# Mamba layer: new PSUM homes for the first B/C projections and the Strassen-style product accumulators, and a new SBUF tag for the cumulative-sum staging tile

A Trainium2 kernel in Tile, reviewed for correctness before it was run.

## The reference

~~~python
import jax, jax.numpy as jnp
from jax import lax
import numpy as np
D_MODEL = 2048
BATCH = 1
SEQ = 512
DEPTH = 1
CHUNK = 64
N_MIXERS = 2
EPS = 1e-6
SSM_EXPAND = 2
D_INNER = SSM_EXPAND * D_MODEL
SSM_HEADDIM = 64
SSM_HEADS = D_INNER // SSM_HEADDIM
SSM_GROUPS = 8
SSM_HEADS_PER_GROUP = SSM_HEADS // SSM_GROUPS
SSM_STATE = 128
SSM_CONV = 4
SSD_CHUNK = CHUNK
CONV_DIM = D_INNER + 2 * SSM_GROUPS * SSM_STATE
SSM_IN = D_INNER + CONV_DIM + SSM_HEADS
DT_MIN = 1e-3
DT_MAX = 1e-1
POOL_EXPAND = 2
D_POOL = POOL_EXPAND * D_MODEL
POOL_WINDOWS = (2, 4, 8, 16)
POOL_GROUPS = len(POOL_WINDOWS)
POOL_GROUP_DIM = D_POOL // POOL_GROUPS
kernel_name = "hybrid_ssd_multiscale_pool_trunk"
def rmsnorm(x, g):
    xf = x.astype(jnp.float32)
    y = xf * lax.rsqrt(jnp.mean(xf * xf, axis=-1, keepdims=True) + EPS)
    return (y * g.astype(jnp.float32)).astype(x.dtype)
def causal_depthwise_conv(x, w, b):
    k_taps = w.shape[0]
    length = x.shape[1]
    xp = jnp.pad(x, ((0, 0), (k_taps - 1, 0), (0, 0)))
    y = b
    for k in range(k_taps):
        y = y + xp[:, k:k + length] * w[k]
    return y
def ssd_chunked_scan(xdt, a_dt, bm, cm):
    bsz, length, g, r, p = xdt.shape
    n = bm.shape[-1]
    n_chunks = length // SSD_CHUNK
    def to_chunks(t):
        t = t.reshape((bsz, n_chunks, SSD_CHUNK) + t.shape[2:])
        return jnp.moveaxis(t, 1, 0)
    mask = jnp.tril(jnp.ones((SSD_CHUNK, SSD_CHUNK), dtype=bool))[None, :, :, None, None]
    def step(state, inp):
        xc, ac, bc, cc = inp
        cs = jnp.cumsum(ac, axis=1)
        seg = cs[:, :, None] - cs[:, None, :]
        decay = jnp.exp(jnp.where(mask, seg, -jnp.inf))
        cb = jnp.einsum("blgn,bsgn->blsg", cc, bc)
        y_diag = jnp.einsum("blsg,blsgr,bsgrp->blgrp", cb, decay, xc)
        y_off = jnp.einsum("blgn,bgrpn,blgr->blgrp", cc, state, jnp.exp(cs))
        last = cs[:, -1]
        w_in = jnp.exp(last[:, None] - cs)
        new_state = state * jnp.exp(last)[..., None, None] + jnp.einsum(
            "bsgn,bsgr,bsgrp->bgrpn", bc, w_in, xc)
        return new_state, y_diag + y_off
    state0 = jnp.zeros((bsz, g, r, p, n), jnp.float32)
    _, ys = lax.scan(step, state0, (to_chunks(xdt), to_chunks(a_dt), to_chunks(bm), to_chunks(cm)))
    return jnp.moveaxis(ys, 0, 1).reshape(bsz, length, g, r, p)
def ssm_mixer(h, w_in, conv_w, conv_b, dt_bias, a_log, d_skip, norm_g, w_out):
    bsz, length, _ = h.shape
    g, r, p, n = SSM_GROUPS, SSM_HEADS_PER_GROUP, SSM_HEADDIM, SSM_STATE
    proj = h @ w_in
    z = proj[..., :D_INNER]
    xbc = proj[..., D_INNER:D_INNER + CONV_DIM]
    dt = proj[..., D_INNER + CONV_DIM:]
    xbc = jax.nn.silu(causal_depthwise_conv(xbc, conv_w, conv_b)).astype(jnp.float32)
    xs = xbc[..., :D_INNER].reshape(bsz, length, g, r, p)
    bm = xbc[..., D_INNER:D_INNER + g * n].reshape(bsz, length, g, n)
    cm = xbc[..., D_INNER + g * n:].reshape(bsz, length, g, n)
    dt = jax.nn.softplus(dt.astype(jnp.float32) + dt_bias.astype(jnp.float32))
    dt = dt.reshape(bsz, length, g, r)
    a = -jnp.exp(a_log.astype(jnp.float32)).reshape(g, r)
    y = ssd_chunked_scan(xs * dt[..., None], dt * a, bm, cm)
    y = y + d_skip.astype(jnp.float32).reshape(g, r, 1) * xs
    y = y.reshape(bsz, length, D_INNER) * jax.nn.silu(z.astype(jnp.float32))
    y = rmsnorm(y, norm_g)
    return y.astype(h.dtype) @ w_out
def pool_mixer(h, w_in, w_group, scale, w_out):
    bsz, length, _ = h.shape
    proj = h @ w_in
    u = proj[..., :D_POOL].astype(jnp.float32).reshape(bsz, length, POOL_GROUPS, POOL_GROUP_DIM)
    gate = proj[..., D_POOL:].astype(jnp.float32)
    cs = jnp.cumsum(u, axis=1)
    pos = jnp.arange(1, length + 1, dtype=jnp.int32)
    means = []
    for gi, win in enumerate(POOL_WINDOWS):
        c = cs[:, :, gi]
        shifted = jnp.pad(c, ((0, 0), (win, 0), (0, 0)))[:, :length]
        cnt = jnp.minimum(pos, win).astype(jnp.float32)[None, :, None]
        means.append((c - shifted) / cnt)
    mixed = jnp.stack(means, axis=2) - u
    mixed = jnp.einsum("blgc,gcd->blgd", mixed, w_group.astype(jnp.float32))
    mixed = mixed.reshape(bsz, length, D_POOL) * scale.astype(jnp.float32)
    y = mixed * jax.nn.silu(gate)
    return y.astype(h.dtype) @ w_out
def setup_inputs(seed: int = 0) -> dict:
    key = jax.random.key(seed)
    ks = jax.random.split(key, 20)
    n_a = (DEPTH + N_MIXERS - 1) // N_MIXERS
    n_b = DEPTH // N_MIXERS
    f32 = jnp.float32
    x = jax.random.normal(ks[0], (BATCH, SEQ, D_MODEL), f32)
    ln_g = 1.0 + 0.05 * jax.random.normal(ks[1], (DEPTH, D_MODEL), f32)
    final_g = 1.0 + 0.05 * jax.random.normal(ks[2], (D_MODEL,), f32)
    ssm_w_in = jax.random.normal(ks[3], (n_a, D_MODEL, SSM_IN), f32) * D_MODEL ** -0.5
    ssm_conv_w = jax.random.normal(ks[4], (n_a, SSM_CONV, CONV_DIM), f32) * SSM_CONV ** -0.5
    ssm_conv_b = 0.01 * jax.random.normal(ks[5], (n_a, CONV_DIM), f32)
    u_dt = jax.random.uniform(ks[6], (n_a, SSM_HEADS), f32)
    dt0 = jnp.exp(u_dt * (np.log(DT_MAX) - np.log(DT_MIN)) + np.log(DT_MIN))
    ssm_dt_bias = dt0 + jnp.log(-jnp.expm1(-dt0))
    ssm_a_log = jnp.log(jax.random.uniform(ks[7], (n_a, SSM_HEADS), f32, 1.0, 16.0))
    ssm_d = 1.0 + 0.1 * jax.random.normal(ks[8], (n_a, SSM_HEADS), f32)
    ssm_norm_g = 1.0 + 0.05 * jax.random.normal(ks[9], (n_a, D_INNER), f32)
    ssm_w_out = jax.random.normal(ks[10], (n_a, D_INNER, D_MODEL), f32) * D_INNER ** -0.5
    pool_w_in = jax.random.normal(ks[11], (n_b, D_MODEL, 2 * D_POOL), f32) * D_MODEL ** -0.5
    pool_w_group = jax.random.normal(ks[12], (n_b, POOL_GROUPS, POOL_GROUP_DIM, POOL_GROUP_DIM), f32) * POOL_GROUP_DIM ** -0.5
    pool_scale = 1.0 + 0.1 * jax.random.normal(ks[13], (n_b, D_POOL), f32)
    pool_w_out = jax.random.normal(ks[14], (n_b, D_POOL, D_MODEL), f32) * D_POOL ** -0.5
    return {"x": x, "ln_g": ln_g, "final_g": final_g,
            "ssm_w_in": ssm_w_in, "ssm_conv_w": ssm_conv_w, "ssm_conv_b": ssm_conv_b,
            "ssm_dt_bias": ssm_dt_bias, "ssm_a_log": ssm_a_log, "ssm_d": ssm_d,
            "ssm_norm_g": ssm_norm_g, "ssm_w_out": ssm_w_out,
            "pool_w_in": pool_w_in, "pool_w_group": pool_w_group,
            "pool_scale": pool_scale, "pool_w_out": pool_w_out}
def reference(x, ln_g, final_g, ssm_w_in, ssm_conv_w, ssm_conv_b, ssm_dt_bias, ssm_a_log,
              ssm_d, ssm_norm_g, ssm_w_out, pool_w_in, pool_w_group, pool_scale, pool_w_out):
    for i in range(DEPTH):
        j = i // N_MIXERS
        hn = rmsnorm(x, ln_g[i])
        if i % N_MIXERS == 0:
            x = x + ssm_mixer(hn, ssm_w_in[j], ssm_conv_w[j], ssm_conv_b[j], ssm_dt_bias[j],
                              ssm_a_log[j], ssm_d[j], ssm_norm_g[j], ssm_w_out[j])
        else:
            x = x + pool_mixer(hn, pool_w_in[j], pool_w_group[j], pool_scale[j], pool_w_out[j])
    return rmsnorm(x, final_g)
_drawn_inputs = setup_inputs
def setup_inputs(seed=0):
    import zlib
    import numpy as np
    out = dict(_drawn_inputs(seed))
    spreads = {}
    factors = {'ssm_conv_b': 5.767}
    for name, (base, spread) in spreads.items():
        noise = np.random.default_rng([zlib.crc32(name.encode()), seed]).standard_normal(out[name].shape)
        drawn = base * np.exp(spread * noise) if base else spread * noise
        out[name] = __import__('jax').numpy.asarray(drawn.astype(out[name].dtype))
    for name, factor in factors.items():
        out[name] = (out[name] * factor).astype(out[name].dtype)
    return out
~~~

## The kernel before

This version deadlocked:

~~~text
DeadlockException: Deadlock detected!
Tile xd_822 (needed by I-823, InstTensorCopy from kernel.py::298) is waiting for a slot of tag 'xd' (without tag= or offset=, a tile's tag is its name) of pool 'ssd' (bufs=1); all of that tag's slots are held by xd_801.
If the tiles on a line above must be live at the same time, raise bufs= for their tag or give some of them another tag.
  line 734, in kernel: with tile.TileContext(nc) as tc:
~~~

~~~python
from contextlib import ExitStack
import numpy as np
import concourse.bass as bass
import concourse.tile as tile
from concourse import mybir
from concourse._compat import with_exitstack
from concourse.masks import make_identity
F32 = mybir.dt.float32
F32R = mybir.dt.float32r
AF = mybir.ActivationFunctionType
ALU = mybir.AluOpType
MANUAL = {mybir.EngineType.PE, mybir.EngineType.SP, mybir.EngineType.Pool}
P = 128
L = 512
DM = 2048
KT = DM // P
DI = 4096
G = 8
H = 64
HD = 64
NC = L // P
UPG = 4
NU = G * UPG
EPS = 1e-6
KH = KT // 2
LH = L // 2
@with_exitstack
def mamba_layer(ctx: ExitStack, tc: tile.TileContext, d: dict, out: bass.AP):
    nc = tc.nc
    V, S, T, Q = nc.vector, nc.scalar, nc.tensor, nc.gpsimd
    sl = slice(None)
    ctx.enter_context(tc.manual_schedule(engines=MANUAL))
    const = ctx.enter_context(tc.tile_pool(name="const", bufs=1))
    wp = ctx.enter_context(tc.tile_pool(name="wp", bufs=3))
    dram = ctx.enter_context(tc.tile_pool(name="dram", bufs=1, space=bass.MemoryType.DRAM))
    def psum(name, bufs):
        return tc.tile_pool(name=name, bufs=bufs, space=bass.MemoryType.PSUM)
    ps_mm = ctx.enter_context(psum("ps_mm", 2))
    ph1 = ExitStack()
    sp = ph1.enter_context(tc.tile_pool(name="ssd", bufs=1))
    phx = ExitStack()
    xp = phx.enter_context(tc.tile_pool(name="xhat", bufs=1, side="right"))
    ps_q = ph1.enter_context(psum("ps_q", 1))
    ps_tr = ph1.enter_context(psum("ps_tr", 2))
    ps_yd = ph1.enter_context(psum("ps_yd", 1))
    ps_yo = ph1.enter_context(psum("ps_yo", 1))
    lng = const.tile([P, KT], F32, name="lng")
    S.dma_start(lng, d["lng"])
    one = const.tile([P, 1], F32, name="one")
    V.memset(one, 1.0)
    S.activation(one, one, AF.Identity)
    par = const.tile([P, 48 * 5 + 2 * NU], F32, name="par")
    convw = par[:, 0:192].rearrange("p (t k) -> p t k", k=4)
    convb = par[:, 192:240]
    dskip = par[:, 240:240 + NU]
    ng = par[:, 240 + NU:240 + 2 * NU]
    dab = const.tile([P, 2 * H], F32, name="dab")
    dtb, expa = dab[:, 0:H], dab[:, H:2 * H]
    def load_piece(src, shape, name="ra"):
        raw = wp.tile(shape, F32, name=name, bufs=2 if name == "ra" else 1)
        nc.sync.dma_start(raw, src)
        return raw
    def split_piece(raw, shape, pool, names=("hi", "lo"), bufs=None):
        hi = pool.tile(shape, F32R, name=names[0], bufs=bufs)
        lo = pool.tile(shape, F32R, name=names[1], bufs=bufs)
        S.copy(out=hi, in_=raw)
        V.tensor_tensor(out=lo, in0=raw, in1=hi, op=ALU.subtract)
        return hi, lo
    def rsqrt_small(dst, ssq, pool, n, width, tag, bufs=1):
        v = pool.tile([P, width], F32, name=f"{tag}_v", bufs=bufs)
        V.tensor_scalar(out=v, in0=ssq, scalar1=1.0 / n, scalar2=EPS, op0=ALU.mult, op1=ALU.add)
        r = pool.tile([P, width], F32, name=f"{tag}_r", bufs=bufs)
        S.activation(r, v, AF.Sqrt)
        V.reciprocal(r, r)
        t = pool.tile([P, width], F32, name=f"{tag}_t", bufs=bufs)
        V.tensor_tensor(out=t, in0=r, in1=r, op=ALU.mult)
        V.tensor_tensor(out=t, in0=t, in1=v, op=ALU.mult)
        V.tensor_scalar(out=t, in0=t, scalar1=-0.5, scalar2=1.5, op0=ALU.mult, op1=ALU.add)
        V.tensor_tensor(out=dst, in0=r, in1=t, op=ALU.mult)
    yscr = [dram.tile([P, UPG, L], F32, name=f"yscr{g}") for g in range(G)]
    cscr = dram.tile([H, L], F32, name="cscr")
    escr = dram.tile([H, 2 * P], F32, name="escr")
    NPL = 8
    seq = [(("B", 0), ("C", 0))]
    for u in range(NU):
        if u % UPG == 2 and u + 2 < NU:
            seq.append((("B", u // UPG + 1), ("C", u // UPG + 1)))
        seq.append((("x", u), ("z", u)))
    plain = [s for pair in (seq[0], seq[1], seq[2], seq[3]) for s in pair]
    quads = seq[NPL // 2:]
    tile_of = {"z": 0, "x": 32, "B": 64, "C": 72}
    QS = 28
    at = {s: i * KT for i, s in enumerate(plain)}
    for i, pair in enumerate(quads):
        for s in pair:
            at[s] = NPL * KT + i * QS
    END = NPL * KT + len(quads) * QS
    WSH = [P, 8, P]
    OSH = [P, 2, L]
    blocks = [[0], [1]] + [[p, p + 1] for p in range(2, 16, 2)]
    wo_order = [(p, s) for blk in blocks[:-1] for s in range(4) for p in blk]
    def wo_src(p, s):
        return d["wo"][p // 2, s, :, p % 2 * 2:p % 2 * 2 + 2, :]
    pieces = {}
    opieces = {}
    rtag = ("ra", "ra", "rb", "rc")
    def w_half(s, half):
        kind, i = s
        return d["wi"][tile_of[kind] + i, :, half * 8:half * 8 + 8, :]
    def get_piece(n):
        if n < 2 * NPL and n not in pieces:
            pieces[n] = split_piece(load_piece(w_half(plain[n // 2], n % 2), WSH, rtag[n % 4]), WSH, wp)
    def get_out(n, name="ra"):
        if n < len(wo_order) and n not in opieces:
            opieces[n] = split_piece(load_piece(wo_src(*wo_order[n]), OSH, name), OSH, op if n % 4 == 3 else wp)
    xh = xp.tile([P, KT, L], F32R, name="xh")
    xl = xp.tile([P, KT, L], F32R, name="xl")
    SSH = [P, 4, LH]
    xr = sp.tile([P, L + 3], F32, name="xr")
    def load_x(k2):
        raw = xp.tile([P, 2, L], F32, name=f"s{k2}")
        n = 2 if k2 else 1
        for j in range(0, 2, n):
            nc.sync.dma_start(raw[:, j:j + n, :], d["xT"][:, 2 * k2 + j:2 * k2 + j + n, :])
        return raw
    def split_x(k2, raw):
        for j in range(2):
            k = 2 * k2 + j
            S.activation(xh[:, k, :], raw[:, j, :], AF.Identity, scale=lng[:, k:k + 1])
            V.scalar_tensor_tensor(out=xl[:, k, :], in0=raw[:, j, :], scalar=lng[:, k:k + 1],
                                   in1=xh[:, k, :].bitcast(F32), op0=ALU.mult, op1=ALU.subtract)
    sx = const.tile([P, L], F32, name="sx")
    sqs = []
    def square_x(k2, raw):
        for j in range(2):
            S.activation(raw[:, j, :], raw[:, j, :], AF.Square)
            sqs.append(raw[:, j, :])
    def add_x(k):
        if k == 0:
            V.tensor_tensor(out=sx, in0=sqs[0], in1=sqs[1], op=ALU.add)
        elif k > 1:
            V.tensor_tensor(out=sx, in0=sx, in1=sqs[k], op=ALU.add)
    def mm_k(ps, w, k8, k):
        hi, lo = w
        T.matmul(ps, hi[:, k8, :], xh[:, k, :], start=k == 0, stop=False)
        T.matmul(ps, hi[:, k8, :], xl[:, k, :], start=False, stop=False)
        T.matmul(ps, lo[:, k8, :], xh[:, k, :], start=False, stop=k == KT - 1)
    ps_bc = [ps_q.tile([P, L], F32, name=n) for n in ("S", "R")]
    w0, raws, xraw = {}, {}, {}
    def bc_raw(t, half):
        raws[t, half] = wp.tile(WSH, F32, name=rtag[2 * half + t], bufs=1 if half else 2)
        names, bufs = (("h1h", "h1l"), 1) if t and half else (("hi", "lo"), None)
        w0[t, half] = [wp.tile(WSH, F32R, name=n, bufs=bufs) for n in names]
    def bc_load(t, half, c):
        nc.sync.dma_start(raws[t, half][:, c, :], w_half(plain[t], half)[:, c, :])
    def bc_split(t, half, c):
        raw, (hi, lo) = raws[t, half], w0[t, half]
        S.copy(out=hi[:, c, :], in_=raw[:, c, :])
        V.tensor_tensor(out=lo[:, c, :], in0=raw[:, c, :], in1=hi[:, c, :], op=ALU.subtract)
    q0, q1 = slice(0, 4), slice(4, 8)
    for t in range(2):
        bc_raw(t, 0)
    bc_load(0, 0, q0)
    xraw[0] = load_x(0)
    bc_load(1, 0, q0)
    xraw[1] = load_x(1)
    bc_load(0, 0, q1)
    bc_load(1, 0, q1)
    xraw[2] = load_x(2)
    for k in range(KT):
        if k == 0:
            bc_split(0, 0, q0)
            split_x(0, xraw[0])
            bc_split(1, 0, q0)
        elif k % 2 == 0:
            split_x(k // 2, xraw[k // 2])
        if k % 2 == 0 and k:
            square_x(k // 2 - 1, xraw.pop(k // 2 - 1))
        if k == 2:
            for t in range(2):
                bc_split(t, 0, q1)
            xraw[3] = load_x(3)
        if k == 4:
            for t in range(2):
                bc_raw(t, 1)
                bc_load(t, 1, sl)
                if t == 0:
                    xraw[4] = load_x(4)
            xraw[5] = load_x(5)
        if k == 6:
            for t in range(2):
                bc_split(t, 1, q0)
            xraw[6] = load_x(6)
            xraw[7] = load_x(7)
        if k == 8:
            for t in range(2):
                bc_split(t, 1, q1)
        if k == 10:
            nc.sync.dma_start(par, d["par"])
            get_piece(4)
            nc.sync.dma_start(dab, d["dab"].partition_broadcast(P))
        if k == 12:
            get_piece(5)
        if k == KT - 1:
            square_x(KT // 2 - 1, xraw.pop(KT // 2 - 1))
        for t in range(2):
            mm_k(ps_bc[t], w0[t, k // 8], k % 8, k)
    ident = const.tile([P, P], F32, name="ident")
    make_identity(nc, ident)
    mask = const.tile([P, 3, P], F32, name="mask")
    Q.memset(mask, 1.0)
    for i in (0, 1):
        Q.affine_select(out=mask[:, i, :], in_=mask[:, i, :], compare_op=ALU.is_ge, fill=0.0, base=0,
                        pattern=[[1, P]], channel_multiplier=-1)
    tri = mask[:, 0, :]
    ones = const.tile([P, P], F32, name="ones")
    Q.memset(ones, 1.0)
    Q.memset(xr[:, 0:3], 0.0)
    rtok = const.tile([P, NC], F32, name="rtok")
    rbc = const.tile([P, L], F32, name="rbc")
    def x_norm():
        pssq = ps_tr.tile([P, L], F32, name="tr")
        for c in range(NC):
            T.matmul(pssq[:, c:c + 1], sx[:, c * P:(c + 1) * P], ones[:, 0:1], start=True, stop=True)
        rsqrt_small(rtok, pssq[:, 0:NC], const, DM, NC, "rx")
        diag = sp.tile([P, NC, P], F32, name="z", bufs=2)
        for c in range(NC):
            V.tensor_scalar(out=diag[:, c, :], in0=ident, scalar1=rtok[:, c:c + 1], scalar2=None, op0=ALU.mult)
        def rest():
            prb = ps_tr.tile([P, L], F32, name="tr")
            for c in range(NC):
                T.matmul(prb[:, c * P:(c + 1) * P], ones, diag[:, c, :], start=True, stop=True)
            V.tensor_copy(out=rbc, in_=prb)
        return rest
    dt = const.tile([P, NC, H], F32, name="dt")
    cs = const.tile([P, NC, H], F32, name="cs")
    nwl = const.tile([P, NC, H], F32, name="nwl")
    win = const.tile([P, 2, H], F32, name="win")
    dts = {}
    def dt_load():
        wd = load_piece(d["wdt"], [P, KT, HD], "rb")
        wa = [sp.tile([P, KT // 2, P], F32R, name=n) for n in ("csb", "m")]
        for i in range(2):
            c = slice(i * 8, i * 8 + 8)
            S.copy(out=wa[i][:, :, 0:H], in_=wd[:, c, :])
            V.tensor_tensor(out=wa[i][:, :, H:P], in0=wd[:, c, :], in1=wa[i][:, :, 0:H], op=ALU.subtract)
        dts["w"] = wa
    def dt_mm():
        ps = ps_tr.tile([P, L], F32, name="tr")
        for k in range(KT):
            w = dts["w"][k // 8][:, k % 8, :]
            T.matmul(ps, w, xh[:, k, :], start=k == 0, stop=False)
            T.matmul(ps, w, xl[:, k, :], start=False, stop=k == KT - 1)
        dr = sp.tile([P, L], F32, name="y", bufs=2)
        V.tensor_tensor(out=dr, in0=ps, in1=rbc, op=ALU.mult)
        dts["r"] = dr
    def dt_softplus():
        pt = ps_tr.tile([P, NC, P], F32, name="tr")
        for c in range(NC):
            T.transpose(pt[:, c, :], dts["r"][:, c * P:(c + 1) * P], ident)
        t0 = sp.tile([P, NC, H], F32, name="z", bufs=2)
        t1 = sp.tile([P, NC, H], F32, name="y", bufs=2)
        t2 = sp.tile([P, NC, H], F32, name="z", bufs=2)
        V.tensor_tensor(out=t0, in0=pt[:, :, 0:H], in1=dtb.unsqueeze(1).to_broadcast([P, NC, H]), op=ALU.add)
        V.tensor_tensor(out=t0, in0=pt[:, :, H:P], in1=t0, op=ALU.add)
        V.scalar_tensor_tensor(out=t1, in0=t0, scalar=-1.0, in1=t0, op0=ALU.mult, op1=ALU.max)
        S.activation(t1, t1, AF.Exp, scale=-1.0)
        V.tensor_scalar(out=t2, in0=t1, scalar1=2.0, scalar2=None, op0=ALU.add)
        V.reciprocal(t2, t2)
        V.tensor_tensor(out=t1, in0=t1, in1=t2, op=ALU.mult)
        V.tensor_tensor(out=t2, in0=t1, in1=t1, op=ALU.mult)
        q = sp.tile([P, NC, H], F32, name="y", bufs=2)
        V.tensor_scalar(out=q, in0=t2, scalar1=1.0 / 17, scalar2=None, op0=ALU.mult)
        for n in (15, 13, 11, 9, 7, 5, 3):
            V.scalar_tensor_tensor(out=q, in0=q, scalar=1.0 / n, in1=t2, op0=ALU.add, op1=ALU.mult)
        V.scalar_tensor_tensor(out=q, in0=q, scalar=1.0, in1=t1, op0=ALU.add, op1=ALU.mult)
        V.tensor_scalar(out=t0, in0=t0, scalar1=0.0, scalar2=None, op0=ALU.max)
        V.scalar_tensor_tensor(out=dt, in0=q, scalar=2.0, in1=t0, op0=ALU.mult, op1=ALU.add)
        S.activation(expa, expa, AF.Exp)
        V.scalar_tensor_tensor(out=t1, in0=dt, scalar=-1.0, in1=expa.unsqueeze(1).to_broadcast([P, NC, H]),
                               op0=ALU.mult, op1=ALU.mult)
        dts["a"] = t1
    def dt_sums():
        pc = ps_tr.tile([P, NC, H], F32, name="tr")
        T.matmul(pc, tri, dts["a"], start=True, stop=True)
        V.tensor_copy(out=cs, in_=pc)
        pl = ps_tr.tile([P, NC, H], F32, name="tr")
        T.matmul(pl, ones, dts["a"], start=True, stop=True)
        V.tensor_tensor(out=nwl, in0=pl, in1=cs, op=ALU.subtract)
        V.tensor_tensor(out=win[:, 0, :], in0=nwl[:, 0, :], in1=pl[:, 1, :], op=ALU.add)
        V.tensor_copy(out=win[:, 1, :], in_=nwl[:, 1, :])
        S.activation(win, win, AF.Exp)
    def dt_spread():
        pct = ps_tr.tile([H, NC, P], F32, name="tr")
        for c in range(NC):
            T.transpose(pct[:, c, :], cs[:, c, :], ident)
        cst = sp.tile([H, NC, P], F32, name="xd")
        V.tensor_copy(out=cst, in_=pct)
        nc.sync.dma_start(cscr, cst.rearrange("h c l -> h (c l)"))
        ec = sp.tile([H, 2, P], F32, name="y", bufs=2)
        S.activation(ec[:, 0, :], cst[:, 2, :], AF.Exp)
        S.activation(ec[:, 1, :], cst[:, 3, :], AF.Exp, bias=cst[:, 2, P - 1:P])
        nc.sync.dma_start(escr, ec.rearrange("h c l -> h (c l)"))
    def conv_silu(t, name):
        ca = sp.tile([P, L], F32, name=name, bufs=2)
        V.tensor_scalar(out=ca, in0=xr[:, 3:L + 3], scalar1=convw[:, t, 3:4], scalar2=convb[:, t:t + 1],
                        op0=ALU.mult, op1=ALU.add)
        for k in range(3):
            V.scalar_tensor_tensor(out=ca, in0=xr[:, k:k + L], scalar=convw[:, t, k:k + 1], in1=ca,
                                   op0=ALU.mult, op1=ALU.add)
        S.activation(ca, ca, AF.Silu)
        return ca
    def normed(ps):
        V.tensor_tensor(out=xr[:, 3:L + 3], in0=ps, in1=rbc, op=ALU.mult)
    def split(src, shape, name, bufs=1):
        hi = sp.tile(shape, F32R, name=name + "h", bufs=bufs)
        lo = sp.tile(shape, F32R, name=name + "l", bufs=bufs)
        S.copy(out=hi, in_=src)
        V.tensor_tensor(out=lo, in0=src, in1=hi, op=ALU.subtract)
        return hi, lo
    gr = [dict() for _ in range(G)]
    un = [dict() for _ in range(NU)]
    def g_b(g):
        gr[g]["B"] = conv_silu(32 + g, "bc")
    def g_bt(g):
        pbt = ps_tr.tile([P, 2, P], F32, name="tr")
        for c in range(2):
            T.transpose(pbt[:, c, :], gr[g]["B"][:, c * P:(c + 1) * P], ident)
        Bt = sp.tile([P, 2, P], F32, name="bt", bufs=2)
        S.copy(out=Bt, in_=pbt)
        gr[g]["Bt"] = Bt
    def g_c(g):
        gr[g]["C"] = conv_silu(40 + g, "bc")
        gr[g]["Cs"] = split(gr[g]["C"][:, LH:L], [P, LH], "cst", 2)
    def g_cb(g):
        cbm = sp.tile([P, 2, 3, P], F32, name="cbm")
        B, C = gr[g]["B"], gr[g]["C"]
        for i in range(2):
            pcb = ps_tr.tile([P, 3, P], F32, name="tr")
            s0 = slice(i * 2 * P, i * 2 * P + P)
            s1 = slice(i * 2 * P + P, (i + 1) * 2 * P)
            T.matmul(pcb[:, 0::2, :], B[:, s0], C[:, i * 2 * P:(i + 1) * 2 * P], start=True, stop=True)
            T.matmul(pcb[:, 1, :], B[:, s1], C[:, s1], start=True, stop=True)
            V.tensor_tensor(out=cbm[:, i], in0=pcb, in1=mask, op=ALU.mult)
        gr[g]["cbm"] = cbm
    def u_load(u):
        csb = sp.tile([P, 2, L], F32, name="csb")
        nc.sync.dma_start(csb, cscr[2 * u:2 * u + 2, :].partition_broadcast(P))
        ecs = sp.tile([P, 2 * P], F32, name="ecs", bufs=3)
        for hh in range(2):
            nc.sync.dma_start(ecs[hh * HD:hh * HD + HD, :], escr[2 * u + hh, :].partition_broadcast(HD))
        un[u]["csb"], un[u]["ecs"] = csb, ecs
    def u_decay(u):
        csb, h0, cbm = un[u]["csb"], 2 * u, gr[u // UPG]["cbm"]
        m = sp.tile([P, 2, 6, P], F32, name="m")
        for i in range(2):
            for hh in range(2):
                h = h0 + hh
                la = csb[:, hh, i * 2 * P:i * 2 * P + P]
                lb = csb[:, hh, i * 2 * P + P:(i + 1) * 2 * P]
                S.activation(m[:, i, hh, :], la, AF.Relu, scale=-1.0, bias=cs[:, 2 * i, h:h + 1])
                S.activation(m[:, i, 2 + hh, :], lb, AF.Relu, scale=-1.0, bias=cs[:, 2 * i + 1, h:h + 1])
                S.activation(m[:, i, 4 + hh, :], lb, AF.Exp, bias=nwl[:, 2 * i, h:h + 1])
        S.activation(m[:, :, 0:4, :], m[:, :, 0:4, :], AF.Exp, scale=-1.0)
        m6 = m.rearrange("p c (b h) l -> p (c b) h l", h=2)
        V.tensor_tensor(out=m6, in0=m6, op=ALU.mult,
                        in1=cbm.rearrange("p c b l -> p (c b) l").unsqueeze(2).to_broadcast([P, 6, 2, P]))
        un[u]["m"] = m
    def u_x(u):
        un[u]["xs"] = conv_silu(u, "xs")
    def u_xt(u):
        xs, h0 = un[u]["xs"], 2 * u
        pt = ps_tr.tile([P, NC, 2, HD], F32, name="tr")
        for c in range(NC):
            T.transpose(pt[:, c], xs[:, c * P:(c + 1) * P], ident)
        xd = sp.tile([P, NC, 2, HD], F32, name="xd")
        V.tensor_tensor(out=xd, in0=pt, in1=dt[:, :, h0:h0 + 2].unsqueeze(3).to_broadcast([P, NC, 2, HD]),
                        op=ALU.mult)
        xw = sp.tile([P, 2, 2, HD], F32, name="xw")
        V.tensor_tensor(out=xw, in0=xd[:, 0:2],
                        in1=win[:, :, h0:h0 + 2].unsqueeze(3).to_broadcast([P, 2, 2, HD]), op=ALU.mult)
        un[u]["xd"], un[u]["xw"] = xd, xw
    def u_state(u):
        pyo = ps_yo.tile([P, 3, P], F32, name="yo")
        Bt, xw = gr[u // UPG]["Bt"], un[u]["xw"]
        for c in range(2):
            T.matmul(pyo[:, 2, :], Bt[:, c, :], xw[:, c].rearrange("p h d -> p (h d)"), start=c == 0, stop=c == 1)
        un[u]["sts"] = split(pyo[:, 2, :], [P, P], "sts")
        un[u]["pyo"] = pyo
    def u_yd(u):
        pyd = ps_yd.tile([P, 2, 2 * P], F32, name="yd")
        xs, x, m = un[u]["xs"], un[u]["xd"], un[u]["m"]
        for i in range(2):
            for hh in range(2):
                r = slice(hh * HD, hh * HD + HD)
                T.matmul(pyd[r, i, :], x[:, 2 * i, hh, :], m[:, i, hh::4, :],
                         start=i == 0, stop=False, skip_group_check=True)
            for hh in range(2):
                r = slice(hh * HD, hh * HD + HD)
                T.matmul(pyd[r, i, P:2 * P], x[:, 2 * i + 1, hh, :], m[:, i, 2 + hh, :],
                         start=False, stop=i == 1, skip_group_check=True)
        y = sp.tile([P, L], F32, name="y", bufs=2)
        V.scalar_tensor_tensor(out=y, in0=xs, scalar=dskip[:, u:u + 1], in1=pyd.rearrange("p c l -> p (c l)"),
                               op0=ALU.mult, op1=ALU.add)
        un[u]["y"] = y
    def u_yo(u):
        y, ecs, z = un[u]["y"], un[u]["ecs"], un[u]["z"]
        pyo = un[u]["pyo"].rearrange("p b l -> p (b l)")[:, 0:2 * P]
        (ah, al), (bh, bl) = un[u]["sts"], gr[u // UPG]["Cs"]
        T.matmul(pyo, ah, bh, start=True, stop=False)
        T.matmul(pyo, ah, bl, start=False, stop=False)
        T.matmul(pyo, al, bh, start=False, stop=True)
        V.tensor_tensor(out=ecs, in0=pyo, in1=ecs, op=ALU.mult)
        V.tensor_tensor(out=y[:, 2 * P:L], in0=y[:, 2 * P:L], in1=ecs, op=ALU.add)
        V.tensor_tensor(out=y, in0=y, in1=z, op=ALU.mult)
        nc.sync.dma_start(yscr[u // UPG][:, u % UPG, :], y)
        if u == 0:
            S.activation(sx, y, AF.Square)
        else:
            S.activation(z, y, AF.Square)
            V.tensor_tensor(out=sx, in0=sx, in1=z, op=ALU.add)
    lo_, hi_ = slice(0, LH), slice(LH, L)
    form = {}
    def x_forms(g, j):
        k = 4 * g + 2 * j
        n1, n2 = [(sp if n in ("csb", "m") else wp).tile([P, 2, L], F32, name=n, bufs=1)
                  for n in (("csb", "m"), ("h1h", "h1l"))[j]]
        for n, k0 in ((n1, k), (n2, KH + k)):
            nc.sync.dma_start(n, d["xT"][:, k0:k0 + 2, :])
            for i in range(2):
                S.activation(n[:, i, :], n[:, i, :], AF.Identity, scale=lng[:, k0 + i:k0 + i + 1])
        if j == 0:
            for f, s in ((1, 0), (2, 4), (4, 8)):
                form[f, g] = [xp.tile(SSH, F32R, name=f"s{s + 2 * g + i}") for i in range(2)]
        jj = slice(2 * j, 2 * j + 2)
        hi = {f: form[f, g][0][:, jj, :] for f in (1, 2, 4)}
        lo = {f: form[f, g][1][:, jj, :] for f in (1, 2, 4)}
        t = {f: lo[f].bitcast(F32) for f in lo}
        V.tensor_tensor(out=t[1], in0=n2[:, :, hi_], in1=n1[:, :, hi_], op=ALU.subtract)
        V.scalar_tensor_tensor(out=t[2], in0=t[1], scalar=-1.0, in1=n1[:, :, lo_], op0=ALU.mult, op1=ALU.subtract)
        V.scalar_tensor_tensor(out=t[4], in0=t[2], scalar=-1.0, in1=n2[:, :, lo_], op0=ALU.mult, op1=ALU.subtract)
        for f in lo:
            S.copy(out=hi[f], in_=t[f])
            V.tensor_tensor(out=lo[f], in0=t[f], in1=hi[f], op=ALU.subtract)
    def x_form3(j):
        kk = slice(2 * j, 2 * j + 2)
        h, lo = xh[:, kk, hi_], xl[:, kk, hi_]
        hf, lf = h.bitcast(F32), lo.bitcast(F32)
        V.tensor_tensor(out=hf, in0=xh[:, kk, lo_], in1=h, op=ALU.subtract)
        V.tensor_tensor(out=lf, in0=xl[:, kk, lo_], in1=lo, op=ALU.subtract)
        V.tensor_tensor(out=lf, in0=hf, in1=lf, op=ALU.add)
        S.copy(out=h, in_=lf)
        V.tensor_tensor(out=lo, in0=lf, in1=h, op=ALU.subtract)
    def q_split(n, f, own=False):
        raw = qs[n][f]
        qs[n, f] = split_piece(raw, WSH, wp, *((("h1h", "h1l"), 1) if own else ()))
    def q_load(n, f, half, tile_, name):
        qs.setdefault(n, {})[f] = load_piece(w_half(quads[n][tile_], half), WSH, name)
    def q_add(n, f, old, half, tile_):
        raw = qs[n][old]
        nc.gpsimd.dma_start(raw, w_half(quads[n][tile_], half), accum_op=ALU.add)
        qs[n][f] = raw
    qs = {}
    def q_events(n):
        b = NPL * KT + n * QS
        for o, f, a in ((-34, q_load, ("R11", 0, 0, "ra")), (-15, q_split, ("R11", True)),
                        (-15, q_add, ("T1", "R11", 0, 1)), (-2, q_split, ("T1",)),
                        (-2, q_add, ("T2", "T1", 1, 1)), (13, q_split, ("T2",)),
                        (13, q_add, ("T4", "T2", 1, 0)), (24, q_split, ("T4",)),
                        (-7, q_load, ("R12", 0, 1, "rb")), (-6, q_add, ("T3", "R12", 1, 1)),
                        (21, q_split, ("T3",)),
                        (-10, q_load, ("R21", 1, 0, "rc")), (1, q_split, ("R21",)),
                        (2, q_load, ("R22", 1, 1, "rc")), (17, q_split, ("R22",))):
            add(b + o, f, n, *a)
    def operand(f, k):
        if f in (1, 2, 4):
            return [x[:, k % 4, :] for x in form[f, k // 4]]
        k0, tt = {11: (0, lo_), 3: (0, hi_), 12: (KH, lo_), 22: (KH, hi_)}[f]
        return [x[:, k0 + k, tt] for x in (xh, xl)]
    def product(ps, w, f, first, step):
        for k in range(KH):
            if k % 2 == 0:
                run(step + k // 2)
            hi, lo = w()
            ah, al = operand(f, k)
            T.matmul(ps, hi[:, k, :], ah, start=first and k == 0, stop=False, skip_group_check=True)
            T.matmul(ps, hi[:, k, :], al, start=False, stop=False, skip_group_check=True)
            T.matmul(ps, lo[:, k, :], ah, start=False, stop=k == KH - 1, skip_group_check=True)
    def pair(n, prev):
        b = NPL * KT + n * QS
        (kp, ip), (kq, iq) = quads[n]
        half = slice((n % 2) * LH, (n % 2) * LH + LH)
        A = ps_mm.tile([P, L], F32, name="mm")
        s_, r_ = [ps_q.tile([P, L], F32, name=x)[:, half] for x in ("S", "R")]
        sn = sp.tile([P, 2, LH], F32, name="sn")
        zq = xr[:, 3:L + 3] if kq == "C" else sp.tile([P, L], F32, name="z", bufs=2)
        W = lambda f: lambda: qs[n, f]
        product(s_, W("R11"), 11, True, b)
        S.copy(out=A[:, lo_], in_=s_)
        if prev:
            prev(b + 4)
        product(r_, W("T1"), 1, True, b + 8)
        S.copy(out=sn[:, 1, :], in_=r_)
        product(A[:, lo_], W("R21"), 12, False, b + 12)
        product(s_, W("T2"), 2, False, b + 16)
        S.copy(out=sn[:, 0, :], in_=s_)
        product(r_, W("R22"), 4, False, b + 20)
        V.tensor_tensor(out=zq[:, lo_], in0=r_, in1=sn[:, 0, :], op=ALU.add)
        product(s_, W("T3"), 3, False, b + 24)
        V.tensor_tensor(out=zq[:, hi_], in0=s_, in1=sn[:, 1, :], op=ALU.add)
        S.copy(out=A[:, hi_], in_=s_)
        if kq == "C":
            V.scalar_tensor_tensor(out=zq, in0=zq, scalar=-1.0, in1=rbc, op0=ALU.mult, op1=ALU.mult)
            g_c(iq)
        else:
            V.tensor_tensor(out=zq, in0=zq, in1=rbc, op=ALU.mult)
            S.activation(zq, zq, AF.Silu, scale=-1.0)
            un[iq]["z"] = zq
        def last(step):
            product(A[:, hi_], W("T4"), 22, False, step)
            normed(A)
            (g_b if kp == "B" else u_x)(ip)
            qs.pop(n)
        return last
    ev = {}
    def add(step, f, *a):
        ev.setdefault(step, []).append((f, a))
    for g in range(1, G):
        b = at["B", g] + (0 if ("B", g) in plain else 20)
        add(b + 30, g_bt, g)
        add(b + 80, g_cb, g)
    ramp = [[57, 62, 54, 73, 84, 90], [48, 57, 48, 66, 82, 88]]
    for u in range(NU):
        w = ramp[u] if u < len(ramp) else [24, 38, 50, 58, 61, 66]
        for o, f in zip(w, (u_load, u_decay, u_xt, u_state, u_yd, u_yo)):
            add(at["x", u] + o, f, u)
    for n in range(len(quads)):
        q_events(n)
    for i in range(4):
        add(49 + 7 * i, x_forms, i // 2, i % 2)
        add(120 + 2 * i, x_form3, i)
    def run(step):
        for f, a in ev.pop(step, ()):
            f(*a)
    def finish(n, ps):
        kind, i = plain[n]
        if kind == "z":
            z = sp.tile([P, L], F32, name="z", bufs=2)
            V.tensor_tensor(out=z, in0=ps, in1=rbc, op=ALU.mult)
            S.activation(z, z, AF.Silu)
            un[i]["z"] = z
        else:
            normed(ps)
            {"B": g_b, "C": g_c, "x": u_x}[kind](i)
    def load_y(p):
        pool = wp if p % 4 == 0 else fp if p % 4 == 3 else op
        yr = (wp if p == 0 else op).tile([P, 2, L], F32, name="ra" if p == 0 else "yr", bufs=1 + (p == 0))
        nc.sync.dma_start(yr, yscr[p // 2][:, p % 2 * 2:p % 2 * 2 + 2, :])
        bufs = 2 if p % 4 in (1, 2) else 1
        h = pool.tile([P, 2, L], F32R, name="h1h" if p % 4 == 0 else "yh", bufs=bufs)
        lo = pool.tile([P, 2, L], F32R, name="h1l" if p % 4 == 0 else "yl", bufs=bufs)
        for j in range(2):
            kk = 2 * p + j
            S.activation(h[:, j, :], yr[:, j, :], AF.Identity, scale=ng[:, kk:kk + 1])
            V.scalar_tensor_tensor(out=lo[:, j, :], in0=yr[:, j, :], scalar=ng[:, kk:kk + 1],
                                   in1=h[:, j, :].bitcast(F32), op0=ALU.mult, op1=ALU.subtract)
        return h, lo
    ys = {}
    def first_y():
        ys[0] = load_y(0)
    add(END - QS + 8, first_y)
    add(END - 9, get_out, 0, "rc")
    add(END - 4, get_out, 1, "rb")
    b0 = 2 * KT
    st = {}
    def norm_a():
        st["rest"] = x_norm()
    def norm_b():
        st["rest"]()
        finish(0, ps_bc[0])
        finish(1, ps_bc[1])
        finish(2, st["x0"])
    for k in range(KT):
        add(b0 + k // 2, add_x, k)
    add(b0 + 3, dt_load)
    add(b0 + 10, norm_a)
    add(b0 + 16, norm_b)
    add(b0 + 16, dt_mm)
    add(b0 + 30, g_bt, 0)
    add(b0 + 26, dt_softplus)
    add(b0 + 37, g_cb, 0)
    add(b0 + 53, dt_sums)
    add(b0 + 56, dt_spread)
    for n in range(2, NPL):
        ps = None
        for k in range(KT):
            if k % 8 == 0:
                get_piece(2 * n + k // 8 + 2)
            run(n * KT + k)
            if ps is None:
                ps = ps_mm.tile([P, L], F32, name="mm")
            mm_k(ps, pieces[2 * n + k // 8], k % 8, k)
            if k % 8 == 7:
                del pieces[2 * n + k // 8]
        if n == 2:
            st["x0"] = ps
        else:
            finish(n, ps)
    prev = None
    for n in range(len(quads)):
        prev = pair(n, prev)
    prev(END)
    phx.close()
    op = ctx.enter_context(tc.tile_pool(name="op", bufs=1, side="right"))
    acc = [op.tile([P, DM], F32, name=f"acc{t}") for t in range(NC)]
    step = END + 4
    def mm_o(ps, blk, w, t):
        tt = slice(t * P, (t + 1) * P)
        n = 2 * len(blk)
        for k in range(n):
            (hi, lo), (yh, yl) = w[k // 2], ys[blk[k // 2]]
            hi, lo, yh, yl = hi[:, k % 2, :], lo[:, k % 2, :], yh[:, k % 2, tt], yl[:, k % 2, tt]
            T.matmul(ps, yh, hi, start=k == 0, stop=False)
            T.matmul(ps, yh, lo, start=False, stop=False)
            T.matmul(ps, yl, hi, start=False, stop=k == n - 1)
    def y_norm():
        pssq = ps_tr.tile([P, L], F32, name="tr")
        for c in range(NC):
            T.matmul(pssq[:, c:c + 1], sx[:, c * P:(c + 1) * P], ones[:, 0:1], start=True, stop=True)
        rsqrt_small(ry, pssq[:, 0:NC], const, DI, NC, "ry")
    ry = const.tile([P, NC], F32, name="ry")
    ps_o = ps_mm
    add(max(ev) + 8, y_norm)
    wlast = []
    def last_piece(i):
        raw = load_piece(wo_src(blocks[-1][i % 2], i // 2), OSH)
        hi = fp.tile(OSH, F32R, name=f"hi{i}") if i < 7 else op.tile(OSH, F32R, name="hi")
        lo = fp.tile(OSH, F32R, name=f"lo{i}") if i < 7 else op.tile(OSH, F32R, name="lo")
        S.copy(out=hi, in_=raw)
        V.tensor_tensor(out=lo, in0=raw, in1=hi, op=ALU.subtract)
        wlast.append((hi, lo))
    fp = None
    n0 = 0
    for kb, blk in enumerate(blocks[:-1]):
        nb = len(blk)
        for s in range(4):
            for t in range(NC):
                if t % 2 == 0 and (nb == 2 or t == 0):
                    get_out(n0 + 2 + t // 2)
                if kb > 3 and s % 2 and t == 1 and len(wlast) < 7:
                    last_piece(len(wlast))
                if kb == 0 and s == 0 and t == 1:
                    ys[1] = load_y(1)
                if s == 2 and t % 2 == 0 and kb and len(blocks[kb + 1]) > t // 2:
                    p = blocks[kb + 1][t // 2]
                    ys[p] = load_y(p)
                for k in range(2 * nb):
                    run(step)
                    step += 1
                c = slice(s * L, (s + 1) * L)
                a = acc[t][:, c]
                if kb == 2 + t:
                    xt = fp.tile([P, L], F32, name="xt", bufs=3)
                    nc.sync.dma_start(xt, d["x"][t * P:(t + 1) * P, c])
                    V.scalar_tensor_tensor(out=a, in0=a, scalar=ry[:, t:t + 1], in1=xt, op0=ALU.mult, op1=ALU.add)
                ps = ps_o.tile([P, L], F32, name="mm")
                mm_o(ps, blk, [opieces[n0 + i] for i in range(nb)], t)
                if kb == 0:
                    S.copy(out=a, in_=ps)
                elif kb <= t + 1:
                    V.tensor_tensor(out=a, in0=ps, in1=a, op=ALU.add)
                else:
                    V.scalar_tensor_tensor(out=a, in0=ps, scalar=ry[:, t:t + 1], in1=a, op0=ALU.mult, op1=ALU.add)
            for i in range(nb):
                del opieces[n0 + i]
            n0 += nb
            if kb == 1 and s == 1:
                assert not ev
                ph1.close()
                ps_o = ctx.enter_context(psum("ps_o", 6))
                fp = ctx.enter_context(tc.tile_pool(name="fp", bufs=1))
                fg = fp.tile([P, DM], F32, name="fg")
                nc.sync.dma_start(fg, d["fg"].partition_broadcast(P))
    last_piece(7)
    for t in range(NC):
        ss = fp.tile([P, 4], F32, name="ss", bufs=2)
        xg = acc[t - 1] if t else fp.tile([P, DM], F32, name="xg")
        for s in range(4):
            ps = ps_o.tile([P, L], F32, name="mm")
            mm_o(ps, blocks[-1], wlast[2 * s:2 * s + 2], t)
            a = acc[t][:, s * L:(s + 1) * L]
            V.scalar_tensor_tensor(out=a, in0=ps, scalar=ry[:, t:t + 1], in1=a, op0=ALU.mult, op1=ALU.add)
            sq = fp.tile([P, L], F32, name="sq", bufs=2)
            S.activation(sq, a, AF.Square, accum_out=ss[:, s:s + 1])
            V.tensor_tensor(out=xg[:, s * L:(s + 1) * L], in0=a, in1=fg[:, s * L:(s + 1) * L], op=ALU.mult)
        s1 = fp.tile([P, 1], F32, name="s1", bufs=2)
        V.tensor_reduce(out=s1, in_=ss, axis=mybir.AxisListType.X, op=ALU.add)
        ro = fp.tile([P, 1], F32, name="ro", bufs=2)
        rsqrt_small(ro, s1, fp, DM, 1, "ro", 2)
        n = 2 if t < NC - 1 else 4
        for i in range(n):
            c = slice(i * (DM // n), (i + 1) * (DM // n))
            if i < n - 1:
                V.tensor_scalar(out=xg[:, c], in0=xg[:, c], scalar1=ro, scalar2=None, op0=ALU.mult)
            else:
                S.activation(xg[:, c], xg[:, c], AF.Identity, scale=ro)
            (nc.sync, nc.scalar)[i // (n - 1)].dma_start(out[t * P:(t + 1) * P, c], xg[:, c])
def layout(x, ln_g, final_g, w_in, conv_w, conv_b, dt_bias, a_log, dsk, norm_g, w_out):
    c = np.ascontiguousarray
    w = w_in[0]
    return {
        "x": c(x[0]),
        "xT": c(x[0].T.reshape(KT, P, L).transpose(1, 0, 2)),
        "lng": c(ln_g[0].reshape(KT, P).T),
        "fg": c(final_g),
        "wi": c(w[:, :10240].reshape(KT, P, 80, P).transpose(2, 1, 0, 3)),
        "wdt": c(w[:, 10240:].reshape(KT, P, H).transpose(1, 0, 2)),
        "par": c(np.concatenate([conv_w[0].reshape(4, 48, P).transpose(2, 1, 0).reshape(P, 192),
                                 conv_b[0].reshape(48, P).T, np.repeat(dsk[0], HD).reshape(NU, P).T,
                                 norm_g[0].reshape(NU, P).T], axis=1)),
        "dab": c(np.concatenate([dt_bias[0], a_log[0]])),
        "wo": c(w_out[0].reshape(G, 4, P, 4, L).transpose(0, 3, 2, 1, 4)),
    }
def kernel(x, ln_g, final_g, ssm_w_in, ssm_conv_w, ssm_conv_b, ssm_dt_bias, ssm_a_log, ssm_d,
           ssm_norm_g, ssm_w_out, **unused):
    import concourse.bacc as bacc
    from concourse.bass_utils import run_bass_kernel_spmd
    arrays = layout(*[np.asarray(a) for a in (x, ln_g, final_g, ssm_w_in, ssm_conv_w, ssm_conv_b,
                                              ssm_dt_bias, ssm_a_log, ssm_d, ssm_norm_g, ssm_w_out)])
    nc = bacc.Bacc("TRN2", target_bir_lowering=False, num_devices=1, dynamic_dma_scratch_size=1024)
    d = {n: nc.dram_tensor(f"in_{n}", a.shape, mybir.dt.from_np(a.dtype), kind="ExternalInput").ap()
         for n, a in arrays.items()}
    out = nc.dram_tensor("out", (L, DM), F32, kind="ExternalOutput").ap()
    with tile.TileContext(nc) as tc:
        mamba_layer(tc, d, out)
    r = run_bass_kernel_spmd(nc, [{f"in_{n}": a for n, a in arrays.items()}], core_ids=[0])
    return r.results[0]["out"].reshape(1, L, DM)
~~~

## The change

The change removes the slot deadlock by staging `cst` in the two-slot `y` tag, so it no longer competes with the live `xd` tile of unit 0. It also gives even and odd pairs their own half-width accumulators `S0`, `R0`, `S1` and `R1`. The next pair's first product then need not wait for the previous pair's evacuation. The first B and C projections move to the `tr` and `yd` accumulators, which are idle during that phase.

~~~diff
--- before.py
+++ after.py
@@ -144,9 +144,9 @@
         hi, lo = w
         T.matmul(ps, hi[:, k8, :], xh[:, k, :], start=k == 0, stop=False)
         T.matmul(ps, hi[:, k8, :], xl[:, k, :], start=False, stop=False)
         T.matmul(ps, lo[:, k8, :], xh[:, k, :], start=False, stop=k == KT - 1)
-    ps_bc = [ps_q.tile([P, L], F32, name=n) for n in ("S", "R")]
+    ps_bc = [ps_tr.tile([P, L], F32, name="tr"), ps_yd.tile([P, L], F32, name="yd")]
     w0, raws, xraw = {}, {}, {}
     def bc_raw(t, half):
         raws[t, half] = wp.tile(WSH, F32, name=rtag[2 * half + t], bufs=1 if half else 2)
         names, bufs = (("h1h", "h1l"), 1) if t and half else (("hi", "lo"), None)
@@ -293,9 +293,9 @@
     def dt_spread():
         pct = ps_tr.tile([H, NC, P], F32, name="tr")
         for c in range(NC):
             T.transpose(pct[:, c, :], cs[:, c, :], ident)
-        cst = sp.tile([H, NC, P], F32, name="xd")
+        cst = sp.tile([H, NC, P], F32, name="y", bufs=2)
         V.tensor_copy(out=cst, in_=pct)
         nc.sync.dma_start(cscr, cst.rearrange("h c l -> h (c l)"))
         ec = sp.tile([H, 2, P], F32, name="y", bufs=2)
         S.activation(ec[:, 0, :], cst[:, 2, :], AF.Exp)
@@ -488,11 +488,10 @@
             T.matmul(ps, lo[:, k, :], ah, start=False, stop=k == KH - 1, skip_group_check=True)
     def pair(n, prev):
         b = NPL * KT + n * QS
         (kp, ip), (kq, iq) = quads[n]
-        half = slice((n % 2) * LH, (n % 2) * LH + LH)
         A = ps_mm.tile([P, L], F32, name="mm")
-        s_, r_ = [ps_q.tile([P, L], F32, name=x)[:, half] for x in ("S", "R")]
+        s_, r_ = [ps_q.tile([P, LH], F32, name=f"{x}{n % 2}") for x in ("S", "R")]
         sn = sp.tile([P, 2, LH], F32, name="sn")
         zq = xr[:, 3:L + 3] if kq == "C" else sp.tile([P, L], F32, name="z", bufs=2)
         W = lambda f: lambda: qs[n, f]
         product(s_, W("R11"), 11, True, b)
~~~

## The check

The check is the build for the chip, then a run in the instruction-level simulator with its race detector on. The run must end, and the outputs must be finite and agree with the reference within bounds. The ways it can end:

A. it passes
B. a data race: two accesses to the same memory (SBUF, PSUM or DRAM) that nothing orders, a PSUM bank conflict among them
C. a semaphore race: a wait that different increments can meet, or an increment or clear that is not ordered with a wait and can change what the wait sees
D. deadlock or hang: instructions wait on each other for ever, whether the build finds the cycle, the simulator stops, or the run times out
E. NaN or inf turns up in an output or on the way
F. wrong values: finite, but they differ from the reference by more than the check allows
G. a read of memory that was never written or still holds another tile's data, or an access out of bounds
H. the build refuses the kernel: no space, an operand or instruction that the hardware rules do not allow, or a check of the builder such as low-precision accumulation
I. the chip stops the program with an error

## The review, before the run

**PSUM budget (least trusted place).** Five PSUM pools are open together until `ph1.close()`. `ps_mm` stays open to the end. The Trainium skill's "PSUM — Partial Sum Buffer" page gives 8 banks of 2 KiB per partition. Tile rounds every PSUM slot up to a whole bank.

- Before: `ps_mm` 2, `ps_q` 2 (`S`, `R`), `ps_tr` 2, `ps_yd` 1, `ps_yo` 1. That is exactly 8.
- After: `ps_q.tile([P, LH], F32, name=f"{x}{n % 2}")` creates four tags, because a tile's name is its tag. `quads` has entries of both parities, so `S0`, `R0`, `S1` and `R1` all exist, each with `bufs=1`.
- A `[P, LH]` fp32 tile is 256 × 4 = 1 KiB, padded to 2 KiB. `ps_q` now needs 4 banks and the total is 2 + 4 + 2 + 1 + 1 = 10, against 8.

Moving `ps_bc` to `ps_tr` and `ps_yd` costs no banks, since those tags already own theirs. The later `psum("ps_o", 6)` does not help: it opens only after `ph1` closes, and 2 + 6 is again all eight. The build should refuse the pools for lack of space.

**If half-bank tiles were packed instead.** The four would fit in two banks, with `S0` and `R0` probably sharing one in creation order. `product(r_, W("T1"), 1, True, b + 8)` starts with `start=True`, which clears the written-bits of the whole bank, including those of `s_`. `product(s_, W("T2"), 2, False, b + 16)` would then overwrite the R11 sum instead of adding to it. Dense packing therefore gives wrong values or a bank conflict, not a pass.

**The old deadlock.**
- `dt_spread` runs at step 32 + 56 = 88, and `u_xt(0)` at 32 + 54 = 86.
- `xd` of unit 0 is held until `u_yd(0)` at step 116. That needs `m`, then `csb`, then `cscr`, which comes from `cst`. This was the cycle.
- With `cst` in `y` (`bufs=2`), the earlier holders are finished. `dr` is read by the transposes at 58, `q` is consumed in the softplus, and `t1` is read by the matmuls at 85.
- `cst` and `ec` take the two slots. Both drain through the exponentials and DMAs before `u_yd(0)` asks for `y` at 116. This is closed.
- `u_xt(1)` at 112 waits for `xd` of unit 0 until 116. Its `pt` holds one `tr` slot, and the PE needs no `tr` slot between those steps. No cycle.

**`ps_bc` in `tr` and `yd`.**
- `ps_bc[0]` holds one `tr` slot from step 0 to `finish(0, ps_bc[0])` at 48.
- `pssq` at 42 takes the other slot and releases it in `rsqrt_small`. `prb` takes it at 48, and its copy into `rbc` precedes the two finishes.
- `dt_mm` is registered after `norm_b` at the same step, so its `tr` tile comes last.
- `yd` is not wanted again until 116. No deadlock here.

**Tags `z` and `mm`.** `z0` is freed at 122, before the first quad writes `zq` near 152. `z1` is freed at 152, before the write near 180. `finish(2, st["x0"])` runs before n = 3 allocates its `mm` tile. Safe.

**SBUF.** `cst` and `xd` are both 2 KiB per partition and `y` is already that size, so the footprint is unchanged.

**Semaphores and DRAM ordering.** No manual waits appear. The `cscr`, `escr` and `yscr` tiles are pool tiles, so Tile orders their writes and reads.

**Numerics and shapes.** `s_` and `r_` were 256 columns wide as slices and still are. The A, `sn` and `zq` expressions are untouched. `ps_bc` tiles remain `[P, L]` and fill one bank.

Chances: A 8%, B 3%, C 1%, D 5%, E 1%, F 4%, G 1%, H 76%, I 1%.

Forecast: H.

## The result

The version was refused by the build.

~~~text
ValueError: Not enough space for pool "ps_yd" with 2 kb per partition, max_allocated=0 in MemoryType.PSUM. There was 0 banks left
  Pool allocated at kernel.py:45
  line 734, in kernel: mamba_layer(tc, d, out)
~~~

## The repair

A later version passed the same check. Against the failing version:

~~~diff
--- before.py
+++ after.py
@@ -57,7 +57,7 @@
     dab = const.tile([P, 2 * H], F32, name="dab")
     dtb, expa = dab[:, 0:H], dab[:, H:2 * H]
     def load_piece(src, shape, name="ra"):
-        raw = wp.tile(shape, F32, name=name, bufs=2 if name == "ra" else 1)
+        raw = wp.tile(shape, F32, name=name, bufs=1 if name == "rb" else 2)
         nc.sync.dma_start(raw, src)
         return raw
     def split_piece(raw, shape, pool, names=("hi", "lo"), bufs=None):
@@ -148,7 +148,7 @@
     ps_bc = [ps_tr.tile([P, L], F32, name="tr"), ps_yd.tile([P, L], F32, name="yd")]
     w0, raws, xraw = {}, {}, {}
     def bc_raw(t, half):
-        raws[t, half] = wp.tile(WSH, F32, name=rtag[2 * half + t], bufs=1 if half else 2)
+        raws[t, half] = wp.tile(WSH, F32, name=rtag[2 * half + t], bufs=1 if half > t else 2)
         names, bufs = (("h1h", "h1l"), 1) if t and half else (("hi", "lo"), None)
         w0[t, half] = [wp.tile(WSH, F32R, name=n, bufs=bufs) for n in names]
     def bc_load(t, half, c):
@@ -433,24 +433,27 @@
             for f, s in ((1, 0), (2, 4), (4, 8)):
                 form[f, g] = [xp.tile(SSH, F32R, name=f"s{s + 2 * g + i}") for i in range(2)]
         jj = slice(2 * j, 2 * j + 2)
-        hi = {f: form[f, g][0][:, jj, :] for f in (1, 2, 4)}
-        lo = {f: form[f, g][1][:, jj, :] for f in (1, 2, 4)}
-        t = {f: lo[f].bitcast(F32) for f in lo}
-        V.tensor_tensor(out=t[1], in0=n2[:, :, hi_], in1=n1[:, :, hi_], op=ALU.subtract)
-        V.scalar_tensor_tensor(out=t[2], in0=t[1], scalar=-1.0, in1=n1[:, :, lo_], op0=ALU.mult, op1=ALU.subtract)
-        V.scalar_tensor_tensor(out=t[4], in0=t[2], scalar=-1.0, in1=n2[:, :, lo_], op0=ALU.mult, op1=ALU.subtract)
-        for f in lo:
-            S.copy(out=hi[f], in_=t[f])
-            V.tensor_tensor(out=lo[f], in0=t[f], in1=hi[f], op=ALU.subtract)
+        t = wp.tile([P, 2, 2, LH], F32, name="rc", bufs=2)
+        t1, t2 = t[:, 0], t[:, 1]
+        def put(f, t):
+            hi, lo = [x[:, jj, :] for x in form[f, g]]
+            S.copy(out=hi, in_=t)
+            V.tensor_tensor(out=lo, in0=t, in1=hi, op=ALU.subtract)
+        V.tensor_tensor(out=t1, in0=n2[:, :, hi_], in1=n1[:, :, hi_], op=ALU.subtract)
+        V.scalar_tensor_tensor(out=t2, in0=t1, scalar=-1.0, in1=n1[:, :, lo_], op0=ALU.mult, op1=ALU.subtract)
+        put(1, t1)
+        V.scalar_tensor_tensor(out=t1, in0=t2, scalar=-1.0, in1=n2[:, :, lo_], op0=ALU.mult, op1=ALU.subtract)
+        put(2, t2)
+        put(4, t1)
     def x_form3(j):
         kk = slice(2 * j, 2 * j + 2)
         h, lo = xh[:, kk, hi_], xl[:, kk, hi_]
-        hf, lf = h.bitcast(F32), lo.bitcast(F32)
-        V.tensor_tensor(out=hf, in0=xh[:, kk, lo_], in1=h, op=ALU.subtract)
-        V.tensor_tensor(out=lf, in0=xl[:, kk, lo_], in1=lo, op=ALU.subtract)
-        V.tensor_tensor(out=lf, in0=hf, in1=lf, op=ALU.add)
-        S.copy(out=h, in_=lf)
-        V.tensor_tensor(out=lo, in0=lf, in1=h, op=ALU.subtract)
+        t = sp.tile([P, 2, LH], F32, name="y", bufs=2)
+        V.tensor_tensor(out=t, in0=xh[:, kk, lo_], in1=h, op=ALU.subtract)
+        V.tensor_tensor(out=t, in0=t, in1=xl[:, kk, lo_], op=ALU.add)
+        V.tensor_tensor(out=t, in0=t, in1=lo, op=ALU.subtract)
+        S.copy(out=h, in_=t)
+        V.tensor_tensor(out=lo, in0=t, in1=h, op=ALU.subtract)
     def q_split(n, f, own=False):
         raw = qs[n][f]
         qs[n, f] = split_piece(raw, WSH, wp, *((("h1h", "h1l"), 1) if own else ()))
@@ -490,7 +493,7 @@
         b = NPL * KT + n * QS
         (kp, ip), (kq, iq) = quads[n]
         A = ps_mm.tile([P, L], F32, name="mm")
-        s_, r_ = [ps_q.tile([P, LH], F32, name=f"{x}{n % 2}") for x in ("S", "R")]
+        s_, r_ = [x[:, (n % 2) * LH:(n % 2) * LH + LH] for x in SR]
         sn = sp.tile([P, 2, LH], F32, name="sn")
         zq = xr[:, 3:L + 3] if kq == "C" else sp.tile([P, L], F32, name="z", bufs=2)
         W = lambda f: lambda: qs[n, f]
@@ -525,9 +528,8 @@
     def add(step, f, *a):
         ev.setdefault(step, []).append((f, a))
     for g in range(1, G):
-        b = at["B", g] + (0 if ("B", g) in plain else 20)
-        add(b + 30, g_bt, g)
-        add(b + 80, g_cb, g)
+        add(at["B", g] + (30 if ("B", g) in plain else 50), g_bt, g)
+        add(at["x", 4 * g] + 24, g_cb, g)
     ramp = [[57, 62, 54, 73, 84, 90], [48, 57, 48, 66, 82, 88]]
     for u in range(NU):
         w = ramp[u] if u < len(ramp) else [24, 38, 50, 58, 61, 66]
@@ -606,6 +608,7 @@
         else:
             finish(n, ps)
     prev = None
+    SR = [ps_q.tile([P, L], F32, name=x) for x in ("S", "R")]
     for n in range(len(quads)):
         prev = pair(n, prev)
     prev(END)
~~~

## Which parts matter

Each of these was run through the same check:

- only the part of the repair at lines 60 to 60 (from `raw = wp.tile(shape, F32, name=name, bufs=2 if name == "ra" else 1)`) of the failing version: was refused by the build ("AssertionError: In a pool, same tags must have the same bufs, align_bytes and offset, but bufs 2 != 1 or align_bytes 32 != 32 or offset None != None for rc /   line 734, in kernel: mamba_layer(tc, d, out) /   line 597, in mamba_layer: get_piece(2 * n + k // 8 + 2)")
- only the part of the repair at lines 151 to 151 (from `raws[t, half] = wp.tile(WSH, F32, name=rtag[2 * half + t], bufs=1 if h`) of the failing version: was refused by the build ("AssertionError: In a pool, same tags must have the same bufs, align_bytes and offset, but bufs 1 != 2 or align_bytes 32 != 32 or offset None != None for rc /   line 734, in kernel: mamba_layer(tc, d, out) /   line 597, in mamba_layer: get_piece(2 * n + k // 8 + 2)")
- only the part of the repair at lines 436 to 444 (from `hi = {f: form[f, g][0][:, jj, :] for f in (1, 2, 4)}`) of the failing version: was refused by the build ("AssertionError: In a pool, same tags must have the same bufs, align_bytes and offset, but bufs 2 != 1 or align_bytes 32 != 32 or offset None != None for rc /   line 737, in kernel: mamba_layer(tc, d, out) /   line 601, in mamba_layer: run(n * KT + k)")
- only the part of the repair at lines 528 to 609 (from `b = at["B", g] + (0 if ("B", g) in plain else 20)`) of the failing version: was refused by the build ("ValueError: Not enough space for pool "ps_tr" with 4 kb per partition, max_allocated=0 in MemoryType.PSUM. There was 0 banks left /   Pool allocated at kernel.py:44 /   line 734, in kernel: mamba_layer(tc, d, out)")
- the repair without its part at lines 60 to 60 (from `raw = wp.tile(shape, F32, name=name, bufs=2 if name == "ra" else 1)`) of the failing version: was refused by the build ("AssertionError: In a pool, same tags must have the same bufs, align_bytes and offset, but bufs 1 != 2 or align_bytes 32 != 32 or offset None != None for rc /   line 737, in kernel: mamba_layer(tc, d, out) /   line 599, in mamba_layer: get_piece(2 * n + k // 8 + 2)")
- the repair without its part at lines 151 to 151 (from `raws[t, half] = wp.tile(WSH, F32, name=rtag[2 * half + t], bufs=1 if h`) of the failing version: was refused by the build ("AssertionError: In a pool, same tags must have the same bufs, align_bytes and offset, but bufs 2 != 1 or align_bytes 32 != 32 or offset None != None for rc /   line 737, in kernel: mamba_layer(tc, d, out) /   line 599, in mamba_layer: get_piece(2 * n + k // 8 + 2)")

## Why

**The fault.** The line `s_, r_ = [ps_q.tile([P, LH], F32, name=f"{x}{n % 2}") for x in ("S", "R")]` gives pool `ps_q` four tags. A tag defaults to the tile's name, and `n % 2` takes both values, so the tags are `S0`, `R0`, `S1` and `R1`. With `bufs=1` each has one slot. A slot holds 256 fp32 values, 1 KiB per partition, but is padded to a 2 KiB bank. Halving the tile's width therefore saved nothing, and `ps_q` grew from two banks to four.

**The message.** The pools are entered in this order: `ps_mm` 2, `ps_q` 4, `ps_tr` 2, `ps_yd` 1, `ps_yo` 1. After the third, 2 + 4 + 2 = 8 banks are gone. Line 45 opens `ps_yd`, so the tool reports `Not enough space for pool "ps_yd" with 2 kb per partition` and `There was 0 banks left`. `ps_yo` would have been short as well, for a total of 10.

The version before needed 2 + 2 + 2 + 1 + 1 = 8. It got through `mamba_layer` and stopped only at the scheduler's deadlock. Moving `ps_bc` to `tr` and `yd` cost no banks, since those tags had theirs already.

**What cures it.** Two lines of the repair work together: `SR = [ps_q.tile([P, L], F32, name=x) for x in ("S", "R")]` and `s_, r_ = [x[:, (n % 2) * LH:(n % 2) * LH + LH] for x in SR]`. They put `ps_q` back at two full-bank tags, while even and odd pairs still use different halves. The demand really falls to 8, so this is a cure and not a silenced check.

The run of lines 528 to 609 alone confirms the arithmetic. It adds the two `SR` tags while `pair` still asks for its four, so `ps_q` needs 6. With `ps_mm` that makes 8, and `ps_tr` (`4 kb`, two banks) finds `0 banks left`. Those `SR` tiles are never written in that run, yet their tags count.

**What has nothing to do with it.** Lines 60 and 151 set the SBUF tag `rc` to two slots, to match `t = wp.tile([P, 2, 2, LH], F32, name="rc", bufs=2)` in `x_forms`. Every run that holds only some of these three stops with `same tags must have the same bufs`. That shows they must agree with each other; it says nothing about PSUM. The fp32 scratch tiles in `x_forms` and `x_form3`, and the new step for `g_cb`, do not touch the bank count.

**Not settled.** The two `SR` lines alone were not run. No run shows whether the failing version with only that cure would pass. The scratch tiles and the `g_cb` step may answer other faults that the refusal hid, or may be there for speed. That `cst` in tag `y` ends the old deadlock is shown only inside the whole passing repair.

## On a chip

No program is built, so nothing reaches a chip. The limit behind the refusal is real: the Trainium skill's "PSUM — Partial Sum Buffer" page gives eight banks per partition, and ten do not exist. The bytes of the four half-width tiles would fit in two banks, so the refusal also rests on Tile's rounding of each slot to a whole bank.

## The review in hindsight

The review was right. The deciding step was to count tags rather than tiles: "`ps_q` now needs 4 banks and the total is 2 + 4 + 2 + 1 + 1 = 10, against 8." It also checked that moving `ps_bc` cost no banks and that `ps_o` opens too late to matter.

It stopped short of naming the pool that would be refused. Its own numbers give it: in the order of entry, 2 + 4 + 2 already fills PSUM before `ps_yd`.

One sentence goes too far: "Dense packing therefore gives wrong values or a bank conflict, not a pass." That holds for the pairing it supposed, `S0` with `R0`, whose accumulations overlap in time. The passing repair does pack two half-width accumulators into a bank, but it puts the two parities of `S` together and the two parities of `R` together. `pair` issues all five products on `s_` and `r_` before the next pair's first product, so no accumulation of the other parity is open in that bank.

The slot traces for `y`, `tr`, `z` and `mm` were not tested by the failing run, because the build stopped first.

## What to carry to other kernels

When a change adds a PSUM tag or puts a loop index into a tile's name, list the pools that are open together, in the order they are opened, and add up slots per tag, each rounded up to whole banks, against eight. A half-bank tile costs as much as a full-bank one, and a tag counts even if its tile is never written. One way to get two half-bank accumulators without more banks is to allocate one full tile and slice it; then check that the accumulations that share the bank are not open together, and that a read of one half is ordered with matmul writes to the other, since bank collisions go by bank and quadrant, not by address. When several calls share one tag, change `bufs` in all of them at once.
